# A change to a kernel

A Trainium2 kernel in raw Bass. Each change is traced through the code before it is run; then its result is given, and at the end why.

## The inputs

From the reference program:

~~~python
D_MODEL = 1024
BATCH = 1
SEQ = 1024
DEPTH = 1
DEC_BATCH = 8
DEC_SEQ = 1
PAST_LEN = 8192
PAGE_SIZE = 128
N_META = 16
MIX_WIDTH = D_MODEL
CONV_CH = MIX_WIDTH // 2
CONV_WIDTH = 3
RET_HEADS = 4
QK_DIM = (MIX_WIDTH // 2) // RET_HEADS
V_DIM = (MIX_WIDTH // 2) // RET_HEADS
RET_WIDTH = RET_HEADS * V_DIM
CHUNK = 128
D_FF = 4 * D_MODEL
ROPE_BASE = 10000.0
EPS = 1e-6
IN_WIDTHS = (CONV_CH, CONV_CH, CONV_CH, RET_HEADS * QK_DIM, RET_HEADS * QK_DIM, RET_WIDTH, RET_WIDTH)
IN_TOTAL = sum(IN_WIDTHS)
SPLITS = tuple(int(s) for s in np.cumsum(IN_WIDTHS)[:-1])
kernel_name = "hymba_conv_retention_decode_step"
_drawn_inputs = setup_inputs
def setup_inputs(seed: int = 0) -> dict:
    key = jax.random.key(seed)
    ks = jax.random.split(key, 16)
    f32 = jnp.float32
    return {
        "x_prompt": jax.random.normal(ks[0], (BATCH, SEQ, D_MODEL), f32),
        "x_sample": jax.random.normal(ks[1], (DEC_BATCH, DEC_SEQ, D_MODEL), f32),
        "cache_conv": jax.random.normal(ks[2], (DEPTH, DEC_BATCH, CONV_WIDTH - 1, CONV_CH), f32),
        "state_ret": 0.5 * jax.random.normal(ks[3], (DEPTH, DEC_BATCH, RET_HEADS, QK_DIM, V_DIM), f32),
        "meta_tokens": jax.random.normal(ks[4], (N_META, D_MODEL), f32),
        "norm_mix": 1.0 + 0.02 * jax.random.normal(ks[5], (DEPTH, D_MODEL), f32),
        "w_in": jax.random.normal(ks[6], (DEPTH, D_MODEL, IN_TOTAL), f32) * D_MODEL ** -0.5,
        "conv_w": jax.random.normal(ks[7], (DEPTH, CONV_WIDTH, CONV_CH), f32) * CONV_WIDTH ** -0.5,
        "w_out": jax.random.normal(ks[8], (DEPTH, MIX_WIDTH, D_MODEL), f32) * MIX_WIDTH ** -0.5,
        "norm_mlp": 1.0 + 0.02 * jax.random.normal(ks[9], (DEPTH, D_MODEL), f32),
        "w_up": jax.random.normal(ks[10], (DEPTH, D_MODEL, D_FF), f32) * D_MODEL ** -0.5,
        "w_down": jax.random.normal(ks[11], (DEPTH, D_FF, D_MODEL), f32) * D_FF ** -0.5,
        "norm_final": 1.0 + 0.02 * jax.random.normal(ks[12], (D_MODEL,), f32),
    }
def setup_inputs(seed=0):
    import zlib
    import numpy as np
    out = dict(_drawn_inputs(seed))
    spreads = {}
    factors = {'norm_mlp': 3.573, 'norm_final': 2.859}
    for name, (base, spread) in spreads.items():
        noise = np.random.default_rng([zlib.crc32(name.encode()), seed]).standard_normal(out[name].shape)
        drawn = base * np.exp(spread * noise) if base else spread * noise
        out[name] = __import__('jax').numpy.asarray(drawn.astype(out[name].dtype))
    for name, factor in factors.items():
        out[name] = (out[name] * factor).astype(out[name].dtype)
    return out
~~~

## The kernel

This version passes the check below. Parts that the changes do not touch are left out, as marked.

~~~python
from contextlib import ExitStack
import concourse.bass as bass
import numpy as np
from concourse import mybir
from concourse.alu_op_type import AluOpType as ALU
F32 = mybir.dt.float32
F32R = mybir.dt.float32r
ACT = mybir.ActivationFunctionType
P = 128
D = 1024
META = 16
SEQ = 1024
SAMPLES = 8
PAST = 8192
HEADS = 4
DFF = 4 * D
EPS = 1e-6
DK = 128
KT = D // P
PROMPT = META + SEQ
COLS = PROMPT + SAMPLES
XT = -(-COLS // P)
LAST = COLS - (XT - 1) * P
TAIL = PROMPT - (XT - 1) * P
# ... lines 25 to 28 left out
CH = D // 2
SCALE = float(DK) ** -0.5
U0, C0, B0, Q0, K0, V0, G0 = (4 * i for i in range(7))
GMIX, GMLP, CW, CACHE = 0, KT, 2 * KT, 2 * KT + 12
PROWS = CACHE + SAMPLES * 2 * 4
GAM, GAMP, GAMT, KDEC, KDECT = range(5)
# ... lines 35 to 40 left out
HALF = (COLS - META) // 2
TQ = HALF // 2
SEQ_OUT = [(n, l) for n in range(KT) for l in ((0, 1) if n < 4 else (1, 0))]
GROUPS = len(SEQ_OUT)
A_OP = ((0, 0), 1, (0, 1), 2, 0, (1, 1), 3)
BANK = (0, 1, 0, 1, 2, 1, 2)
STARTS = (True, True, False, False, True, False, False)
UNITS = DFF // P // 2
LASTU = UNITS - 1
BLOCKS = 8
# ... lines 51 to 58 stand in the diff
OF_STEP = (None, 1, 0, 3, 3, 2, 1)
FIRST_AT = (2, 3, 4, 6)
def cols(half):
    c0 = META + HALF * half
    return c0, c0 + HALF
# ... lines 64 to 69 left out
    return wide(t) if n < 2 else wide(t, CONV0) if n < 4 else narrow(t)
def narrow(t):
    return START[t], START[t] + TW
WARM = (7, 12)
AHEAD = {}
# ... lines 75 to 82 stand in the diff
    return P * i, min(P * i + P, COLS)
def program(nc, io):
    ctx = ExitStack()
    with ctx:
        place = [16512]
        def at(name, shape, dt, offset):
            return nc.alloc_sbuf_tensor_at(name, [P, *shape], dt, offset=offset)
# ... lines 90 to 94 left out
        def sem(name):
            return ctx.enter_context(nc.semaphore(name))
# ... lines 97 to 101 left out
        wv_hi = at("wv_hi", [KT, CH], F32R, y)
        wv_lo = at("wv_lo", [KT, CH], F32R, y + KT * CH * 4)
# ... lines 104 to 106 left out
        o = region(XT * CH * 4 + 4 * W4)
        v = at("v", [XT, CH], F32, o)
        k_rot = at("k_rot", [COLS], F32, o + XT * CH * 4)
        q_rot = at("q_rot", [COLS], F32, o + XT * CH * 4 + W4)
        cosr = at("cosr", [COLS], F32, o + XT * CH * 4 + 2 * W4)
        sinr = at("sinr", [COLS], F32, o + XT * CH * 4 + 3 * W4)
        OP = 4 * 4 * HALF
        y_hi = at("y_hi", [KT, 2, HALF], F32R, o)
# ... lines 115 to 122 left out
        x_raw = at("x_raw", [3, D], F32, t)
# ... lines 124 to 140 left out
        S = at("S", [P], F32, region(512))
# ... lines 142 to 148 left out
        small = at("small", [104], F32, region(416))
        eps = small[:, 0:1]
# ... lines 151 to 153 left out
        ssq_f, std_f, rstd_f = small[:, 96:98], small[:, 100:102], small[:, 102:104]
        c_tail = at("c_tail", [HEADS, 2 + SAMPLES], F32, region(160))
        z0 = rstd_at
        O_END = o + 4 * OP
        S_LAST = z0 + 4 * OP
        S_NEXT = S_LAST + 4 * 2 * HALF
        assert S_NEXT + 4 * HALF <= ident_at
        OP_HI = (z0, a + 2 * OP, a, y, z0 + 2 * OP, y + 2 * OP, o)
        OP_LO = (z0 + OP, a + 3 * OP, a + OP, y + OP, z0 + 3 * OP, y + 3 * OP, o + OP)
        b_hi = [at(f"b_hi{i}", [4, HALF], F32R, OP_HI[i]) for i in range(7)]
        b_lo = [at(f"b_lo{i}", [4, HALF], F32R, OP_LO[i]) for i in range(7)]
        h_sq = at("h_sq", [HALF], F32, O_END)
        ssq_h = at("ssq_h", [2, HALF], F32, S_LAST)
        r_all = at("r_all", [2, HALF], F32, S_LAST)
        b_one = at("b_one", [HALF], F32, S_NEXT)
# ... lines 169 to 173 left out
        up_s = [at(f"up_s{i}", [512], F32, p) for i, p in enumerate((S_NEXT, o2 + 12288, O_END, o2 + 12288 + 2176))]
        up_s0 = [up_s[0], at("up_f1", [512], F32, w), at("up_f2", [512], F32, w + 2048), up_s[3]]
        std_row = [at("std_row0", [2, TQ], F32, o2 + 12288), at("std_row1", [2, TQ], F32, O_END)]
        std_col = at("std_col", [12], F32, S_NEXT + 2080)
        h_in = at("h_in", [4, HALF], F32, w)
# ... lines 179 to 181 left out
        a1 = at("a1", [4, HALF], F32, o2)
# ... lines 183 to 185 left out
        m_hi = [[at(f"m_hi{p}_{j}", [2, HALF], F32R, mid_place(p, j, 0)) for j in range(7)] for p in range(2)]
        m_lo = [[at(f"m_lo{p}_{j}", [2, HALF], F32R, mid_place(p, j, 1)) for j in range(7)] for p in range(2)]
        m_raw = [[at(f"m_raw{p}_{j}", [2, HALF], F32, mid_place(p, j, 1)) for j in range(7)] for p in range(2)]
# ... lines 189 to 193 left out
            if n == 1:
                return SECOND[i]
            return FREE[(7 * (n - 2) + i) // 2] + 2048 * ((7 * (n - 2) + i) % 2)
        dn_hi = [[at(f"dn_hi{n}_{i}", [2, P], F32R, dn_place(n, i)) for i in range(7)] for n in range(4)]
        dn_lo = [[at(f"dn_lo{n}_{i}", [2, P], F32R, dn_place(n, i) + 1024) for i in range(7)] for n in range(4)]
# ... lines 199 to 205 stand in the diff
            return prm[:, GMLP + n:GMLP + n + 1]
        def acc(n, which):
            row, half = ACC[n][which]
            return hid[:, row, META + HALF * half:META + HALF * half + HALF]
        h_dram = nc.dram_tensor("h_dram", (P, KT, COLS - META), F32, kind="Internal").ap()
        s_dram = nc.dram_tensor("s_dram", (COLS - META,), F32, kind="Internal").ap()
        r_dram = nc.dram_tensor("r_dram", (COLS - META,), F32, kind="Internal").ap()
        m_dram = nc.dram_tensor("m_dram", (UNITS, P, 7, HALF), F32, kind="Internal").ap()
        pair = [ctx.enter_context(nc.psum_tensor(f"pair{i}", [P, 2, 512], F32)) for i in range(4)]
        bank = [pair[i // 2][:, i % 2, :] for i in range(8)]
        MAIN = bank[0:3]
        O_B, SC_B, KT_B, S_B, SMP_B = bank[3:8]
        XT_B = [(bank[3], bank[4]), (bank[5], bank[6])]
# ... lines 219 to 221 left out
        vs_out, state_in, vbc_in, gain_in = sem("vs_out"), sem("state_in"), sem("vbc_in"), sem("gain_in")
        state_out, S_out, conv_out = sem("state_out"), sem("S_out"), sem("conv_out")
        y_stored = [sem(f"y_stored{i}") for i in range(4)]
# ... lines 225 to 251 left out
        dn_done, dn_read = sem("dn_done"), sem("dn_read")
        mid_in, mid_high, mid_ready = [sem(f"mid_in{j}") for j in range(7)], sem("mid_high"), sem("mid_ready")
        h_back, closed, gathered = [sem(f"h_back{i}") for i in range(4)], sem("closed"), sem("gathered")
        fT_done, fsq_done, fstd_done, frstd_done, f_ready = (sem(n) for n in (
# ... lines 256 to 271 left out
        def half_bank(i):
            return bank[BANK[i]]
        def out_pair(gi):
            return pair[gi % 3 if gi < 12 else 3 if gi == 12 else (gi - 1) % 3]
        def final_bank(i):
            return pair[(3, 2, 3, 2, 3, 2, 1, 0, 3)[i]]
        def final_rows(i):
            l, c0, c1 = FINAL[i]
            return (c1 - c0) * (2 if l is None else 1)
# ... lines 281 to 284 left out
        def _(sp):
# ... lines 286 to 361 left out
            def store_row(q, j):
                which = (0, 6, 2).index(j)
# ... lines 364 to 391 left out
            def load_h(n, i):
                which = (1, 0, 3, 2)[i]
                f, l = n + 4 * (which // 2), which % 2
                if n:
                    sp.wait_ge(dn_read, 7 * (n - 1) + FIRST_AT[i])
                sp.dma_start(h_in[:, i, :], h_dram[:, f, HALF * l:HALF * l + HALF]).then_inc(h_back[i], 16)
# ... lines 398 to 426 left out
            for wi in range(NW):
                b, n = wi // 4, wi % 4
                if wi + 2 < NW:
# ... lines 430 to 436 left out
                        load_mid(7 * (b + 1) + j)
                if wi == 1:
                    store_sums(LASTU)
            sp.wait_ge(dn_done, 7 * (NW - 4))
# ... lines 441 to 456 stand in the diff
            sp.wait_ge(S_out, 16 * HEADS + 16)
        @block.gpsimd
        def _(pool):
            g = nc.gpsimd
            def gain(slot, loaded, gtile, ktiles=KT, k0=0):
                pool.wait_ge(raw_in[slot], loaded)
                wt = unit(slot, ktiles)
                gb = prm[:, gtile + k0:gtile + k0 + ktiles].unsqueeze(2).to_broadcast([P, ktiles, 1024 // ktiles])
                g.tensor_tensor(wt, wt, gb, ALU.mult).then_inc(w_gained, 1)
# ... lines 466 to 470 left out
            g.tensor_tensor(cosr[:, :], cosr[:, :], rstd_b[:, :], ALU.mult)
            g.tensor_tensor(sinr[:, :], sinr[:, :], rstd_b[:, :], ALU.mult).then_inc(rope_ready, 1)
            pool.wait_ge(w_ready, U_IN)
            g.memset(q_smp[:, :, :], 0.0).then_inc(qsmp_set, 1)
            def head(h, last):
                for n in range(INUNITS):
                    if n + 2 < INUNITS:
                        gain((n + 2) % 3, raw_loaded_in(h, n + 2), GMIX)
                    elif not last:
                        gain((n + 2) % 3, raw_loaded_in(h + 1, n + 2 - INUNITS), GMIX)
                    if n < 2:
                        for t in range(NT):
# ... lines 483 to 486 left out
                            g.tensor_tensor(dst[:, a0:a1], rot1[:, s, 0:a1 - a0], rot2[:, s, 0:a1 - a0], ALU.add).then_inc(rot_added, 1)
                    if n == 1:
# ... lines 489 to 491 left out
                        g.tensor_tensor(q_dec[:, 0:full].rearrange("p (c i) -> p c i", i=P),
                                        q_rot[:, 0:full].rearrange("p (c i) -> p c i", i=P),
                                        dec[:, bass.ds(h, 1), :].to_broadcast([P, XT - 1, P]), ALU.mult)
                        g.tensor_tensor(q_dec[:, full:full + TAIL].unsqueeze(1), q_rot[:, full:full + TAIL].unsqueeze(1),
                                        dec[:, bass.ds(h, 1), 0:TAIL], ALU.mult).then_inc(q_ready, 1)
                    if n == 2:
                        for t in range(NT):
                            pool.wait_ge(main_read, G_HEAD * h + (G_IN + NT * n + t + 1))
                            a0, a1 = unit_cols(n, t)
                            g.tensor_tensor(u_n[:, a0:a1], u_n[:, a0:a1], rstd_b[:, a0:a1], ALU.mult).then_inc(u_ready, 1)
                    if n == 4:
                        pool.wait_ge(conv_done, h + 1)
                        yc = y_raw[:, bass.ds(h, 1), META:COLS]
                        g.tensor_tensor(yc, yc, rstd_b[:, META:COLS].unsqueeze(1), ALU.mult).then_inc(gate_ready, 1)
# ... lines 506 to 508 left out
            def residual(n):
                g.tensor_tensor(hid[:, n, META:COLS], x_hi[:, n, META:COLS], x_lo[:, n, META:COLS], ALU.add).then_inc(xs_done, 1)
            def up_sum(u, i):
# ... lines 512 to 524 left out
                if i == 0:
                    g.tensor_tensor(sums[0][:, :], a21, a22, ALU.add).then_inc(up_sums, 1)
# ... lines 527 to 529 left out
                elif i == 2:
# ... lines 531 to 547 left out
            def down_sum(wi):
# ... lines 549 to 556 left out
                g.tensor_tensor(dn_s[0][:, :, :], a21, a22, ALU.add).then_inc(dn_sums, 1)
# ... lines 558 to 562 left out
            def down_low(wi, i):
                n = dn_slot(wi)
                src = dn_raw[wi % 2][:, 2 * A_OP[i][0] + A_OP[i][1], :, :] if i in (0, 2, 5) else dn_s[A_OP[i]][:, :, :]
                pool.wait_ge(dn_high, 7 * wi + i + 1)
                g.tensor_tensor(dn_lo[n][i][:, :, :], src, dn_hi[n][i][:, :, :], ALU.subtract).then_inc(dn_ready, 1)
            for wi in range(NW):
                down_sum(wi)
                for i in range(7):
# ... lines 571 to 577 stand in the diff
                    g.tensor_tensor(c, c, a1[:, n, c0:c1], ALU.add).then_inc(closed, 1)
# ... lines 579 to 594 stand in the diff
            def high(slot, dst_slot, used, dst=w_hi):
                if used is not None:
                    act.wait_ge(main_done, used)
                s.activation(dst[:, dst_slot, :], w_raw[:, slot, :], ACT.Copy).then_inc(w_high, 1)
            act.sem_inc(state_out, 16)
            act.sem_inc(S_out, 16)
            def x_high(i):
                c0, c1 = tok(i)
                for hf in range(2):
                    act.wait_ge(xT_done, 2 * i + hf + 1)
                    src = XT_B[i % 2][hf][:, :].rearrange("p (k c) -> p k c", c=P)[:, :, 0:c1 - c0]
                    s.activation(x_hi[:, 4 * hf:4 * hf + 4, c0:c1], src, ACT.Copy).then_inc(xhi_done, 1)
            for i in range(XT):
                rows = tok(i)[1] - tok(i)[0]
                if i != 1:
                    x_high(i)
                if i == 0:
# ... lines 612 to 614 left out
                    for u in range(U_IN):
                        act.wait_ge(raw_in[u], 16)
                        for k in (2 * u, 2 * u + 1):
                            ins = s.activation(wv_hi[:, k, :], unit(u, 2)[:, k % 2, :], ACT.Copy, scale=prm[:, GMIX + k:GMIX + k + 1])
                        ins.then_inc(w_high, 1)
                    x_high(1)
                act.wait_ge(x_in[i % 3], 16 * (i // 3 + 1) + 16 * (i % 3 == 0) + 16 * (i == XT - 1))
                s.activation(q_dec[0:rows, 0:D], x_raw[0:rows, i % 3, :], ACT.Square, accum_out=ssq_x[0:rows, i:i + 1]).then_inc(ssqx_done, 1)
# ... lines 623 to 625 left out
                s.activation(std_x[0:rows, i:i + 1], ssq_x[0:rows, i:i + 1], ACT.Sqrt, scale=1.0 / D, bias=eps[0:rows, :]).then_inc(stdx_done, 1)
# ... lines 627 to 629 left out
            act.dma_start(io["v_smp"], v[TAIL:LAST, XT - 1, :]).then_inc(vs_out, 16)
            def retention(h, step):
                if step:
                    c = step - 1
                    rows = P if c < XT - 1 else TAIL
                    act.wait_ge(o_done, 9 * h + c + 1)
                    s.activation(o_tok[0:rows, c, :], O_B[0:rows, 0:P], ACT.Copy)
                    s.activation(O_B[0:rows, P:2 * P], O_B[0:rows, 0:P], ACT.Square, accum_out=ms_o[0:rows, c:c + 1]).then_inc(o_read, 1)
                    act.wait_ge(o_read, 9 * h + c + 1)
                if step < XT:
                    c = step
                    rows = P if c < XT - 1 else TAIL
                    kd = KDEC if c < XT - 1 else KDECT
                    wait_alone(act, score_done, 9 * h + c + 1)
                    s.activation(k_tok[0:rows, c % 2, :], KT_B[0:rows, 0:P], ACT.Copy,
                                 scale=hsc[0:rows, bass.ds(h, 1), kd:kd + 1].rearrange("p a b -> p (a b)")).then_inc(ktok_ready, 1)
            def y_high(parts, l):
                c0, c1 = cols(l)
                for k0, k1 in parts:
                    ins = s.activation(y_hi[:, k0:k1, l, :], y_raw[:, k0:k1, c0:c1], ACT.Copy)
                ins.then_inc(yhi_done, 1)
            def head(h, last):
                for n in range(INUNITS):
# ... lines 653 to 657 left out
                    for t in range(NT):
# ... lines 659 to 661 left out
                        if j == 4:
                            act.wait_ge(rot_added, 6 * h + 3)
                            s.activation(k_smp, k_rot[:, PROMPT:COLS], ACT.Copy, scale=SCALE).then_inc(ksmp_ready, 1)
                            s.activation(v_tail[0:TAIL, :].unsqueeze(1), v[0:TAIL, XT - 1:XT, bass.ds(h * P, P)], ACT.Copy).then_inc(vtail_ready, 1)
                        if j == 5:
                            wait_alone(act, state_in, 16 * h + 16)
                            s.activation(state[:, :, :], state[:, :, :], ACT.Copy,
                                         scale=hsc[:, bass.ds(h, 1), GAM:GAM + 1].rearrange("p a b -> p (a b)")).then_inc(state_dec, 1)
# ... lines 670 to 778 left out
            def down_split(wi, i):
# ... lines 780 to 790 left out
                if i in (0, 2, 5):
                    act.wait_ge(dn_in[wi % 2], 64 * (wi // 2 + 1))
                    src = dn_raw[wi % 2][:, 2 * A_OP[i][0] + A_OP[i][1], :, :]
                else:
                    act.wait_ge(dn_sums, 4 * wi + A_OP[i] + 1)
                    src = dn_s[A_OP[i]][:, :, :]
                s.activation(dn_hi[n][i][:, :, :], src, ACT.Copy).then_inc(dn_high, 1)
            def mid_split(m):
                b, j = m // 7, m % 7
                act.wait_ge(mid_in[j], 16 * (b + 1))
                s.activation(m_hi[b % 2][j][:, :, :], m_raw[b % 2][j][:, :, :], ACT.Copy).then_inc(mid_high, 1)
            def squared(q, which):
                act.wait_ge(up_scaled, 4 * q + which + 1)
                x = (hid_half(0, 0), hid_half(6, 0), hid_half(2, 0), hid_half(3, 1))[which]
                s.activation(x, x, ACT.Square).then_inc(mid_set, 1)
# ... lines 806 to 808 left out
            for q in range(UNITS):
                for i in range(7):
                    if i == 0:
# ... lines 812 to 818 left out
                        s.activation(hid_half(0, 1).rearrange("p (t c) -> p t c", c=TQ), pair[0][:, :, 0:TQ], ACT.Copy).then_inc(s1_done, 1)
# ... lines 820 to 824 left out
                    if q == 0 and i == 2:
                        act.wait_ge(up_done, 3)
                        act.wait_ge(op_low[3], 1)
                        s.activation(hid_half(0, 0).rearrange("p (t c) -> p t c", c=TQ), pair[0][:, :, 0:TQ], ACT.Copy).then_inc(x_copied, 1)
# ... lines 829 to 847 left out
            for q, (b, n, ts) in enumerate(DN):
                for i in range(7):
# ... lines 850 to 853 left out
                    elif q < 8:
                        for wi, j in AHEAD.get(7 * q + i, ()):
                            down_split(wi, j)
                    elif q + 2 < NW:
                        down_split(q + 2, i)
                    if q == 0 and i == 3:
                        squared(LASTU, 3)
# ... lines 861 to 873 stand in the diff
            def low(slot, dst_slot, high_count, lo=w_lo, hi=w_hi):
                dve.wait_ge(w_high, high_count)
                d.tensor_tensor(lo[:, dst_slot, :], w_raw[:, slot, :], hi[:, dst_slot, :], ALU.subtract).then_inc(w_ready, 1)
            dve.sem_inc(y_ready, 3)
            d.memset(eps, EPS).then_inc(const_set, 1)
            d.memset(ones[:, :], 1.0).then_inc(const_set, 1)
            def read_v(i):
                rows = tok(i)[1] - tok(i)[0]
                gi = max(2 * i - 1, 0)
                dve.wait_ge(main_done, gi + 1)
                d.tensor_scalar(v[0:rows, i, :], MAIN[gi % 3][0:rows, :], rstd_x[0:rows, i:i + 1], None, ALU.mult).then_inc(main_read, 1)
# ... lines 885 to 889 left out
            def row_rms(i):
                rows = tok(i)[1] - tok(i)[0]
                dve.wait_ge(stdx_done, i + 1)
                d.reciprocal(rstd_x[0:rows, i:i + 1], std_x[0:rows, i:i + 1]).then_inc(rstdx_done, 1)
                dve.wait_ge(rstdx_done, i + 1)
                d.tensor_scalar(diag[0:rows, i % 2, 0:rows], ident[0:rows, 0:rows], rstd_x[0:rows, i:i + 1], None, ALU.mult).then_inc(diag_done, 1)
            dve.wait_ge(ident_in, 16)
            def x_low(i):
                c0, c1 = tok(i)
                for hf in range(2):
                    dve.wait_ge(xhi_done, 2 * i + hf + 1)
                    src = XT_B[i % 2][hf][:, :].rearrange("p (k c) -> p k c", c=P)[:, :, 0:c1 - c0]
                    d.tensor_tensor(x_lo[:, 4 * hf:4 * hf + 4, c0:c1], src, x_hi[:, 4 * hf:4 * hf + 4, c0:c1], ALU.subtract).then_inc(xlo_done, 1)
            for i in range(XT):
                if i != 1:
                    x_low(i)
                if i == 0:
                    for u in range(U_IN):
                        dve.wait_ge(w_high, u + 1)
                        for k in (2 * u, 2 * u + 1):
                            ins = d.scalar_tensor_tensor(out=wv_lo[:, k, :], in0=unit(u, 2)[:, k % 2, :], scalar=prm[:, GMIX + k:GMIX + k + 1],
                                                         in1=wv_hi[:, k, :], op0=ALU.mult, op1=ALU.subtract)
                        ins.then_inc(w_ready, 1)
# ... lines 913 to 928 left out
            def retention(h, step):
                if step:
# ... lines 931 to 936 left out
                    else:
                        dve.wait_ge(S_ready, 9 * h + c)
                        d.scalar_tensor_tensor(out=S[:, :], in0=S[:, :], scalar=hsc[:, bass.ds(h, 1), gp:gp + 1].rearrange("p a b -> p (a b)"),
                                               in1=S_B[:, 0:P], op0=ALU.mult, op1=ALU.add).then_inc(S_ready, 1)
                if step < XT:
                    c = step
                    rows = P if c < XT - 1 else TAIL
                    dve.wait_ge(score_done, 9 * h + c + 1)
                    d.tensor_tensor(s_msk[0:rows, c % 2, 0:rows].unsqueeze(1), SC_B[0:rows, 0:rows].unsqueeze(1), mask[0:rows, bass.ds(h, 1), 0:rows], ALU.mult).then_inc(masked, 1)
            def y_low(parts, l, count):
                c0, c1 = cols(l)
                dve.wait_ge(yhi_done, count)
                for k0, k1 in parts:
                    ins = d.tensor_tensor(y_lo[:, k0:k1, c0:c1], y_raw[:, k0:k1, c0:c1], y_hi[:, k0:k1, l, :], ALU.subtract)
# ... lines 951 to 1130 left out
            def split(x):
                return x.rearrange("p (t c) -> p t c", c=TQ)
# ... lines 1133 to 1163 left out
            for q in range(UNITS):
                yb, zb = pair[1][:, :, 0:TQ], pair[2][:, :, 0:TQ]
                for i in range(7):
# ... lines 1167 to 1169 left out
                    if i == 1:
                        dve.wait_ge(up_done, 7 * q + 2)
                        dve.wait_ge(s1_done, q + 1)
                        d.tensor_tensor(u2, yb, s1, ALU.add).then_inc(up_read, 1)
# ... lines 1174 to 1177 left out
                    if i == 3:
                        dve.wait_ge(up_done, 7 * q + 4)
                        d.tensor_tensor(u3, yb, s1, ALU.add).then_inc(up_read, 1)
                    if i == 4:
# ... lines 1182 to 1187 left out
                        d.tensor_tensor(b22, zb, u3, ALU.add).then_inc(up_read, 1)
                    if i == 5:
# ... lines 1190 to 1192 left out
                        d.tensor_tensor(b21, yb, s1, ALU.add).then_inc(up_read, 1)
                    if i == 6:
                        dve.wait_ge(up_done, 7 * q + 7)
                        d.tensor_tensor(b12, zb, u2, ALU.add).then_inc(up_read, 1)
# ... lines 1197 to 1207 left out
                    elif i >= 2:
                        mid_low(i - 2, 0)
                        mid_low(i - 2, 1)
                    if q == 0 and i == 3:
# ... lines 1212 to 1214 left out
                        d.reciprocal(std_col[0:86, :], std_col[0:86, :]).then_inc(rstd2_done, 1)
# ... lines 1216 to 1218 left out
                        scaled(0, 0)
                        scaled(0, 1)
                    if q == 0 and i == 6:
                        scaled(0, 2)
# ... lines 1223 to 1244 stand in the diff
                            dve.wait_ge(mid_sums, 4 * UNITS)
                        if i == 2:
                            dve.wait_ge(first_saved[LASTU % 2], stores(UNITS, LASTU % 2))
                        if i == 3:
# ... lines 1249 to 1252 left out
                    if i == 0:
                        to = split(a1[:, n, c0:c1])
                    else:
                        to = split(acc(n, OF_STEP[i])[:, c0:c1])
                    if i == 0 and b == 0:
                        d.tensor_copy(to, src).then_inc(dn_read, 1)
                    elif b == 0 and i in (1, 2, 3, 5):
                        k = (1, 2, 3, 5).index(i)
                        dve.wait_ge(h_back[k], 16 * n + 16)
                        d.tensor_tensor(to, src, split(h_in[:, k, :]), ALU.add).then_inc(dn_read, 1)
                    else:
                        if i == 4:
                            dve.wait_ge(dn_read, 7 * q + 4)
                        if q >= NW and i >= 5:
                            dve.wait_ge(closed, 3 * (q - NW + 4) + i - 4)
                        d.tensor_tensor(to, src, to, ALU.add).then_inc(dn_read, 1)
# ... lines 1269 to 1273 left out
                    if q == 1 and i < 4:
                        mid_sum(LASTU, i)
                    if b < BLOCKS - 1:
                        for back in (1, 2):
# ... lines 1278 to 1286 stand in the diff
            def three(out, pairs, waits=None, middle=None):
                for i, (sh, sl, mh, ml) in enumerate(pairs):
                    if waits and i in waits:
                        pe.wait_ge(*waits[i])
                    m_.matmul(out, sh, mh, start=i == 0, stop=False)
                    m_.matmul(out, sh, ml, start=False, stop=False)
                    ins = m_.matmul(out, sl, mh, start=False, stop=i == len(pairs) - 1)
                    if middle and i == len(pairs) // 2 - 1:
                        middle()
                return ins
            def transposes(i):
                c0, c1 = tok(i)
                rows = c1 - c0
# ... lines 1300 to 1302 left out
                for k in range(KT):
                    ins = m_.transpose(XT_B[i % 2][k // 4][:, P * (k % 4):P * (k % 4) + rows], x_raw[0:rows, i % 3, P * k:P * k + P], ident[0:rows, 0:rows])
                    if k % 4 == 3:
                        ins.then_inc(xT_done, 1)
# ... lines 1307 to 1323 left out
            def rms_columns(i):
                c0, c1 = tok(i)
                rows = c1 - c0
# ... lines 1327 to 1329 left out
                m_.matmul(MAIN[gi % 3][:, 0:rows], ones[0:rows, :], diag[0:rows, i % 2, 0:rows], start=True, stop=True).then_inc(main_done, 1)
# ... lines 1331 to 1350 left out
            def retention(h, step):
                if step:
# ... lines 1353 to 1355 left out
                    rows = TAIL if tail else P
# ... lines 1357 to 1378 left out
            def head(h, last):
                for n in range(INUNITS):
                    pe.wait_ge(w_ready, INUNITS * h + (U_IN + n + 1))
                    for t in range(NT):
# ... lines 1383 to 1398 left out
                        if j == 14:
                            pe.wait_ge(o_normed, h + 1)
                            pe.wait_ge(S_ready, 9 * h + 9)
                            for c in range(XT):
                                rows = P if c < XT - 1 else TAIL
                                dst = (SC_B, KT_B, S_B)[c // 4][:, P * (c % 4):P * (c % 4) + rows]
                                ins = m_.transpose(dst, o_tok[0:rows, c, :], ident[0:rows, 0:rows])
# ... lines 1406 to 1413 left out
            for h in range(HEADS):
                ins = m_.transpose(SMP_B[0:2 + SAMPLES, P * h:P * h + P], c_tail[:, h, :], ident[:, :])
            ins.then_inc(ctailT_done, 1)
            def out_group(gi):
# ... lines 1418 to 1430 left out
                for t in range(2):
                    for idx, k in enumerate(K_ORDER):
# ... lines 1433 to 1439 left out
                        ins = m_.matmul(to, sl, mh, start=False, stop=idx == KT - 1)
                ins.then_inc(main_done, 1)
            def row_sums(t):
# ... lines 1443 to 1446 left out
                for l in range(2):
                    ins = m_.matmul(pair[3][:, l, 0:TQ], ones[:, :], ssq_h[:, l, TQ * t:TQ * t + TQ], start=True, stop=True)
                ins.then_inc(sum_done, 1)
            for gi in range(GROUPS):
                out_group(gi)
            def product(to, shs, sls, mhs, mls, i):
                last = len(mhs) - 1
                more = not STARTS[i]
                for k in range(len(mhs)):
                    m_.matmul(to, shs[k], mhs[k], start=STARTS[i] and k == 0, stop=False, skip_group_check=more)
                    m_.matmul(to, shs[k], mls[k], start=False, stop=False, skip_group_check=more)
                    ins = m_.matmul(to, sls[k], mhs[k], start=False, stop=k == last, skip_group_check=more)
                return ins
            for q in range(UNITS):
                for i in range(7):
                    pe.wait_ge(up_ready, 7 * q + i + 1)
                    if i == 0:
                        if q == 0:
                            pe.wait_ge(h_done, GROUPS - 2)
                        elif q == 1:
# ... lines 1467 to 1469 left out
                    elif i == 2:
                        pe.wait_ge(s1_done, q + 1)
                    elif i in (1, 4) and q:
                        pe.wait_ge(up_read, 5 * q - (1 if i == 1 else 0))
                    elif i == 3:
                        pe.wait_ge(up_read, 5 * q + 1)
                    elif i >= 5:
# ... lines 1477 to 1482 left out
                            pe.wait_ge(h_done, GROUPS)
                    for t in range(2):
                        ins = product(pair[BANK[i]][:, t, 0:TQ], [up_hi[i][:, k, :] for k in range(4)], [up_lo[i][:, k, :] for k in range(4)],
                                      [b_hi[i][:, k, TQ * t:TQ * t + TQ] for k in range(4)], [b_lo[i][:, k, TQ * t:TQ * t + TQ] for k in range(4)], i)
# ... lines 1487 to 1504 stand in the diff
            for q, (b, n, ts) in enumerate(DN):
                wi = q if q < NW else q - 3
                for i in range(7):
                    pe.wait_ge(dn_ready, 7 * wi + i + 1)
                    pe.wait_ge(mid_ready, 14 * b + 2 * i + 2)
                    if i == 0:
                        if q:
                            pe.wait_ge(dn_read, 7 * q - 4)
                        else:
                            pe.wait_ge(up_scaled, 4 * LASTU + 1)
                    elif i in (1, 4):
                        if q:
                            pe.wait_ge(dn_read, 7 * q - (1 if i == 1 else 0))
                        else:
                            pe.wait_ge(up_read, 5 * UNITS - (1 if i == 1 else 0))
                    elif i < 4:
                        pe.wait_ge(dn_read, 7 * q + i - 1)
                    else:
# ... lines 1523 to 1534 stand in the diff
    inv = (f(1) / np.power(f(10000), np.arange(0, DK, 2, dtype=f) / f(DK))).astype(f)
    pos = np.concatenate([np.arange(PROMPT, dtype=f), np.full(SAMPLES, PAST, f)])
    ang = (pos[None, :] * inv[:, None]).astype(f)
    cos, sin = np.cos(ang).astype(f), np.sin(ang).astype(f)
# ... lines 1539 to 1543 left out
    for h, g in enumerate(gamma):
# ... lines 1545 to 1561 left out
_OUTS = {
    "y_prompt": (1, SEQ, D),
    "y_sample": (SAMPLES, 1, D),
    "new_conv_prompt": (1, 1, 2, CH),
    "new_ret_prompt": (1, 1, HEADS, DK, DK),
    "new_conv_sample": (1, SAMPLES, 2, CH),
    "new_ret_sample": (1, SAMPLES, HEADS, DK, DK),
}
def kernel(**inputs):
# ... lines 1571 to 1573 left out
    arrays, io = {}, {}
# ... lines 1575 to 1578 left out
    for name, a in arrays.items():
        io[name[:-5]] = nc.dram_tensor(name, a.shape, mybir.dt.from_np(a.dtype), kind="ExternalInput").ap()
    for name, shape in _OUTS.items():
        io[name] = nc.dram_tensor(name + "_dram", shape, F32, kind="ExternalOutput").ap()
    io["v_smp"] = nc.dram_tensor("v_smp_dram", (SAMPLES, CH), F32, kind="Internal").ap()
# ... lines 1584 to 1586 left out
~~~

## The check

Each version is built for the chip and then run in the instruction-level simulator with its race detector on. The run must end, and the outputs must be finite and agree with the reference within bounds. A version can fail by a data race, a semaphore race, a deadlock, NaN or inf, wrong values, a read of memory that it has not written, or a refusal by the build. The simulator fills memory that was never written with NaN and refuses most reads of bytes that still belong to an earlier tile. The race detector takes semaphore waits and drains, with what follows from them, as order. Queue order serves between TensorE's matmuls and transposes, except in the row-tile case below; on another engine it does not order a compute instruction's write after an earlier compute instruction's read, whatever the distance. It also counts as data races, when nothing orders them, two engines on one PSUM bank and 32-partition quadrant, reads included; two matmuls from different row tiles of one tiling mode into one bank and quadrant; and two Pool instructions in which different Q7 cores both read or both write the same 16 partitions, the cores being counted from each operand's start partition. A wait on an engine's compute instruction covers its earlier compute instructions. Most reads of SBUF or PSUM bytes last written under another tensor's name are refused, padding included.

## Change 1, to the kernel above

~~~diff
--- before.py
+++ after.py
@@ -51,8 +51,10 @@
 DN = [(b, n, (0, 1)) for b in range(BLOCKS) for n in range(4 if b < BLOCKS - 1 else 1)] + [(BLOCKS - 1, n, (t,)) for t in range(2) for n in range(1, 4)]
 ND = len(DN)
 NW = 4 * BLOCKS
-FINAL_AT = {(NW, 3): 0, (NW + 1, 0): 1, (NW + 1, 5): 2, (NW + 2, 3): 3}
-NORM_AT = {(NW + 1, 1): 0, (NW + 1, 3): 1, (NW + 2, 1): 2, (NW + 2, 6): 3}
+FINAL_AT = {(NW, 2): 0, (NW, 5): 1, (NW + 1, 2): 2, (NW + 1, 5): 3, (NW + 2, 1): 4}
+NORM_AT = {(NW, 5): (0, 0), (NW, 6): (0, 1), (NW + 1, 2): (1, 0), (NW + 1, 3): (1, 1), (NW + 1, 5): (2, 0), (NW + 1, 6): (2, 1),
+           (NW + 2, 1): (3, 0), (NW + 2, 2): (3, 1), (NW + 2, 4): (4, 0), (NW + 2, 5): (4, 1)}
+EARLY_AT = (NW + 2, 4)
 def dn_slot(wi):
     return wi - NW + 4 if wi >= NW - 2 else 1 if wi > 4 and wi % 2 else 0
 ACC = [[(4, 1), (5, 1), (6, 1), (7, 1)], [(0, 1), (7, 0), (1, 1), (2, 1)], [(0, 0), (3, 1), (1, 0), (2, 0)], [(3, 0), (4, 0), (5, 0), (6, 0)]]
@@ -75,8 +77,15 @@
 for _wi in range(5, 10):
     for _i in range(7):
         AHEAD.setdefault(min(28 + (28 * (_wi - 5) + 4 * _i) // 5 + 1, 55), []).append((_wi, _i))
-FINAL = [(l, c, c + P) for l in range(2) for c in (0, P)] + [(0, 256, 384), (None, 496, HALF), (0, 384, 496), (1, 256, 384), (1, 384, 496)]
-REST = 5
+EDGE = (0, 2 * P + 4, HALF)
+FINAL = [(l, c, c + P) for l in range(2) for c in (0, P)] + [(None, 2 * P, EDGE[1]), (0, EDGE[1], 388), (1, EDGE[1], 388), (1, 388, HALF), (0, 388, HALF)]
+REST, FIRST_LATE, LAST_TILE = 4, 5, 8
+EARLY_F, LATE_F = (0, 1, 2, 4, 5, 6), (3, 7)
+Y_FREE = {4: 1, 5: 1, 6: 1, 7: 1, 8: 3}
+def dn_cols(ts):
+    return (0, HALF) if len(ts) == 2 else (EDGE[ts[0]], EDGE[ts[0] + 1])
+def final_count(i):
+    return i + 1 + (i >= FIRST_LATE)
 def chunk_step(half):
     return half - 15 if 15 <= half <= 15 + XT else None
 def tok(i):
@@ -199,7 +208,8 @@
         gain_f = at("gain_f", [D], F32, FREE[11])
         y_out = [at(f"y_out{s}", [D], F32, FREE[(12, 13, 9, 10)[s]]) for s in range(4)]
         sq_f = at("sq_f", [2, 512], F32, S_LAST)
-        rest_f = at("rest_f", [KT, 2 * (HALF - 496)], F32, O_END)
+        ssq_p, eps_p = small[:, 98:99], small[:, 99:100]
+        rest_f = at("rest_f", [KT, 2 * (EDGE[1] - 2 * P)], F32, O_END)
         def hid_half(n, l):
             return hid[:, n, META + HALF * l:META + HALF * l + HALF]
         def gain_at(n):
@@ -441,16 +451,22 @@
             sp.dma_start(gain_f[:, :], io["norm_final"].unsqueeze(0).to_broadcast([P, D])).then_inc(gain_in, 16)
             for i, (l, c0, c1) in enumerate(FINAL):
                 sp.wait_ge(f_ready, i + 1)
-                y = y_out[i % 4]
-                if l is not None:
+                y, n = y_out[i % 4], c1 - c0
+                if l is None:
+                    for half in range(2):
+                        r0 = HALF * half + c0
+                        sp.dma_start(io["y_prompt"][0, r0:r0 + n, :], y[n * half:n * half + n, :]).then_inc(y_stored[i % 4], 16)
+                elif i == LAST_TILE:
+                    for f in range(2):
+                        sp.wait_ge(f_ready, i + 1 + f)
+                        sp.dma_start(io["y_prompt"][0, c0:c1, CH * f:CH * f + CH], y[:, CH * f:CH * f + CH]).then_inc(y_stored[i % 4], 16)
+                elif l and c1 == HALF:
+                    sp.dma_start(io["y_prompt"][0, HALF + c0:SEQ, :], y[0:n - SAMPLES, :]).then_inc(y_stored[i % 4], 16)
+                    sp.dma_start(io["y_sample"].rearrange("b s d -> (b s) d"), y[n - SAMPLES:n, :]).then_inc(y_stored[i % 4], 16)
+                else:
                     r0 = HALF * l + c0
-                    sp.dma_start(io["y_prompt"][0, r0:r0 + c1 - c0, :], y[0:c1 - c0, :]).then_inc(y_stored[i % 4], 16)
-                else:
-                    n = c1 - c0
-                    sp.dma_start(io["y_prompt"][0, c0:c1, :], y[0:n, :]).then_inc(y_stored[i % 4], 16)
-                    sp.dma_start(io["y_prompt"][0, HALF + c0:SEQ, :], y[n:2 * n - SAMPLES, :]).then_inc(y_stored[i % 4], 16)
-                    sp.dma_start(io["y_sample"].rearrange("b s d -> (b s) d"), y[2 * n - SAMPLES:2 * n, :]).then_inc(y_stored[i % 4], 16)
-            for i, count in enumerate((3, 4, 2, 2)):
+                    sp.dma_start(io["y_prompt"][0, r0:r0 + n, :], y[0:n, :]).then_inc(y_stored[i % 4], 16)
+            for i, count in enumerate((5, 2, 2, 3)):
                 sp.wait_ge(y_stored[i], 16 * count)
             sp.wait_ge(conv_out, 48)
             sp.wait_ge(state_out, 16 * HEADS + 16)
@@ -571,7 +587,7 @@
                     down_low(wi, i)
             def close(q):
                 b, n, ts = DN[q]
-                c0, c1 = TQ * ts[0], TQ * (ts[-1] + 1)
+                c0, c1 = dn_cols(ts)
                 for which, seen in ((2, 1), (1, 2), (3, 5)):
                     pool.wait_ge(dn_read, 7 * q + (seen if q >= NW else 7))
                     c = acc(n, which)[:, c0:c1]
@@ -579,16 +595,13 @@
             def gather(n):
                 for which in range(4):
                     l = which % 2
-                    g.tensor_copy(rest_f[:, n + 4 * (which // 2), 20 * l:20 * l + 20], acc(n, which)[:, 496:HALF]).then_inc(gathered, 1)
+                    g.tensor_copy(rest_f[:, n + 4 * (which // 2), 4 * l:4 * l + 4], acc(n, which)[:, 2 * P:EDGE[1]]).then_inc(gathered, 1)
             for q in range(NW - 4, ND):
                 close(q)
                 if q == NW:
-                    pool.wait_ge(closed, 3)
-                    gather(0)
-                if q >= NW:
-                    pool.wait_ge(dn_read, 7 * q + 7)
-                    pool.wait_ge(closed, 3 * (q - NW + 5))
-                    gather(DN[q][1])
+                    pool.wait_ge(closed, 12)
+                    for n in range(4):
+                        gather(n)
         @block.scalar
         def _(act):
             s = nc.scalar
@@ -861,13 +874,21 @@
                     if q == 0 and i == 0:
                         mid_split(6)
             for i in range(len(FINAL)):
-                rows = final_rows(i)
-                act.wait_ge(fT_done, i + 1)
-                s.activation(sq_f[0:rows, :, :], final_bank(i)[0:rows, :, :], ACT.Square, accum_out=ssq_f[0:rows, i % 2:i % 2 + 1]).then_inc(fsq_done, 1)
-                act.wait_ge(fsq_done, i + 1)
+                rows, count = final_rows(i), final_count(i)
+                fs = 0
+                if i == FIRST_LATE:
+                    fs = 3 * P
+                    act.wait_ge(fT_done, i + 1)
+                    s.activation(sq_f[:, :, 0:fs], final_bank(i)[:, :, 0:fs], ACT.Square, accum_out=ssq_p).then_inc(fsq_done, 1)
+                act.wait_ge(fT_done, count)
+                s.activation(sq_f[0:rows, :, fs:CH], final_bank(i)[0:rows, :, fs:CH], ACT.Square, accum_out=ssq_f[0:rows, i % 2:i % 2 + 1]).then_inc(fsq_done, 1)
+                act.wait_ge(fsq_done, count)
                 if i >= 2:
-                    act.wait_ge(frstd_done, i - 1)
-                s.activation(std_f[0:rows, i % 2:i % 2 + 1], ssq_f[0:rows, i % 2:i % 2 + 1], ACT.Sqrt, scale=1.0 / D, bias=eps[0:rows, :]).then_inc(fstd_done, 1)
+                    act.wait_ge(frstd_done, final_count(i - 2))
+                if i == FIRST_LATE:
+                    act.wait_ge(frstd_done, i + 1)
+                s.activation(std_f[0:rows, i % 2:i % 2 + 1], ssq_f[0:rows, i % 2:i % 2 + 1], ACT.Sqrt, scale=1.0 / D,
+                             bias=(eps_p if i == FIRST_LATE else eps)[0:rows, :]).then_inc(fstd_done, 1)
         @block.vector
         def _(dve):
             d = nc.vector
@@ -1223,22 +1244,35 @@
                         scaled(0, 3)
             def split(x):
                 return x.rearrange("p (t c) -> p t c", c=TQ)
-            def final_norm(i):
-                rows = final_rows(i)
-                dve.wait_ge(fstd_done, i + 1)
-                d.reciprocal(rstd_f[0:rows, i % 2:i % 2 + 1], std_f[0:rows, i % 2:i % 2 + 1]).then_inc(frstd_done, 1)
-                dve.wait_ge(frstd_done, i + 1)
-                if i == 0:
-                    dve.wait_ge(gain_in, 16)
-                if i >= 4:
-                    dve.wait_ge(y_stored[i % 4], 16 * (i // 4))
-                d.scalar_tensor_tensor(out=y_out[i % 4][0:rows, :].rearrange("p (h c) -> p h c", h=2), in0=final_bank(i)[0:rows, :, :],
-                                       scalar=rstd_f[0:rows, i % 2:i % 2 + 1], in1=gain_f[0:rows, :].rearrange("p (h c) -> p h c", h=2),
-                                       op0=ALU.mult, op1=ALU.mult).then_inc(f_ready, 1)
+            def final_norm(i, part=None):
+                rows, j = final_rows(i), i % 2
+                if part != 1:
+                    dve.wait_ge(fstd_done, i + 1)
+                    d.reciprocal(rstd_f[0:rows, j:j + 1], std_f[0:rows, j:j + 1]).then_inc(frstd_done, 1)
+                    dve.wait_ge(frstd_done, final_count(i))
+                    if i == 0:
+                        dve.wait_ge(gain_in, 16)
+                    if i >= 4:
+                        dve.wait_ge(y_stored[i % 4], 16 * Y_FREE[i])
+                if part is None:
+                    d.scalar_tensor_tensor(out=y_out[i % 4][0:rows, :].rearrange("p (h c) -> p h c", h=2), in0=final_bank(i)[0:rows, :, :],
+                                           scalar=rstd_f[0:rows, j:j + 1], in1=gain_f[0:rows, :].rearrange("p (h c) -> p h c", h=2),
+                                           op0=ALU.mult, op1=ALU.mult).then_inc(f_ready, 1)
+                else:
+                    f0, f1 = CH * part, CH * part + CH
+                    ins = d.scalar_tensor_tensor(out=y_out[i % 4][0:rows, f0:f1], in0=final_bank(i)[0:rows, part, :], scalar=rstd_f[0:rows, j:j + 1],
+                                                 in1=gain_f[0:rows, f0:f1], op0=ALU.mult, op1=ALU.mult)
+                    if part or i == LAST_TILE:
+                        ins.then_inc(f_ready, 1)
+            def first_sums():
+                dve.wait_ge(fsq_done, FIRST_LATE + 1)
+                d.tensor_scalar(eps_p, ssq_p, 1.0 / D, EPS, ALU.mult, ALU.add).then_inc(frstd_done, 1)
             for q, (b, n, ts) in enumerate(DN):
-                c0, c1 = TQ * ts[0], TQ * (ts[-1] + 1)
+                c0, c1 = dn_cols(ts)
+                def split(x):
+                    return x.unsqueeze(1) if len(ts) == 1 else x.rearrange("p (t c) -> p t c", c=TQ)
                 for i in range(7):
-                    src = half_bank(i)[:, 0:TQ].unsqueeze(1) if len(ts) == 1 else pair[BANK[i]][:, :, 0:TQ]
+                    src = half_bank(i)[:, 0:c1 - c0].unsqueeze(1) if len(ts) == 1 else pair[BANK[i]][:, :, 0:TQ]
                     dve.wait_ge(dn_done, 7 * q + i + 1)
                     if (b, n) == (0, 2):
                         if i == 1:
@@ -1278,9 +1312,12 @@
                             if i - back in mid_step(n):
                                 mid_low(7 * (b + 1) + mid_step(n)[i - back], back - 1)
                     if (q, i) in NORM_AT:
-                        final_norm(NORM_AT[(q, i)])
-            for i in range(4, len(FINAL)):
+                        final_norm(*NORM_AT[(q, i)])
+            first_sums()
+            for i in range(FIRST_LATE, LAST_TILE):
                 final_norm(i)
+            for part in range(2):
+                final_norm(LAST_TILE, part)
         @block.tensor
         def _(pe):
             m_ = nc.tensor
@@ -1487,18 +1524,23 @@
                     ins.then_inc(up_done, 1)
                     if q == 0 and i < 2:
                         row_sums(i)
-            def final_transposes(i):
+            def final_transposes(i, fs=range(KT), early=False):
                 l, c0, c1 = FINAL[i]
-                pe.wait_ge(closed, 12 if i < 4 else 21)
-                if i == 4:
+                if early:
+                    pe.wait_ge(closed, 18)
+                    pe.wait_ge(dn_read, 7 * (ND - 1))
+                else:
+                    pe.wait_ge(closed, 12 if i < FIRST_LATE else 21)
+                if i == FIRST_LATE and not early:
                     pe.wait_ge(dn_read, 7 * ND)
+                    pe.wait_ge(fsq_done, FIRST_LATE + 1)
                 if i in (2, 3, 4, 5):
                     pe.wait_ge(f_ready, i - 1)
                 elif i == 8:
                     pe.wait_ge(f_ready, 5)
                 if i == REST:
                     pe.wait_ge(gathered, 16)
-                for f in range(KT):
+                for f in fs:
                     src = rest_f[:, f, :] if l is None else acc(f % 4, 2 * (f // 4) + l)[:, c0:c1]
                     ins = m_.transpose(final_bank(i)[0:final_rows(i), f // 4, P * (f % 4):P * (f % 4) + P], src, ident[:, :])
                 ins.then_inc(fT_done, 1)
@@ -1523,12 +1565,16 @@
                         pe.wait_ge(dn_read, 7 * q + i - 1)
                     wn = dn_slot(wi)
                     for t in ts:
-                        ins = product(half_bank(i)[:, 0:TQ] if len(ts) == 1 else pair[BANK[i]][:, t, 0:TQ], [dn_hi[wn][i][:, k, :] for k in range(2)], [dn_lo[wn][i][:, k, :] for k in range(2)],
-                                      [m_hi[b % 2][i][:, k, TQ * t:TQ * t + TQ] for k in range(2)], [m_lo[b % 2][i][:, k, TQ * t:TQ * t + TQ] for k in range(2)], i)
+                        c0, c1 = dn_cols(ts) if len(ts) == 1 else (TQ * t, TQ * t + TQ)
+                        ins = product(half_bank(i)[:, 0:c1 - c0] if len(ts) == 1 else pair[BANK[i]][:, t, 0:TQ], [dn_hi[wn][i][:, k, :] for k in range(2)], [dn_lo[wn][i][:, k, :] for k in range(2)],
+                                      [m_hi[b % 2][i][:, k, c0:c1] for k in range(2)], [m_lo[b % 2][i][:, k, c0:c1] for k in range(2)], i)
                     ins.then_inc(dn_done, 1)
                     if (q, i) in FINAL_AT:
                         final_transposes(FINAL_AT[(q, i)])
-            for i in range(4, len(FINAL)):
+                    if (q, i) == EARLY_AT:
+                        final_transposes(FIRST_LATE, EARLY_F, True)
+            final_transposes(FIRST_LATE, LATE_F)
+            for i in range(FIRST_LATE + 1, len(FINAL)):
                 final_transposes(i)
 def tables():
     f = np.float32
~~~

### Trace

1. Hunks in diff order.
 - Schedule: `FINAL_AT`, `NORM_AT` (now in halves) and `EARLY_AT` are set anew.
 - Tiles: `EDGE`, `FINAL`, `REST`, `FIRST_LATE`, `LAST_TILE`, `Y_FREE`, `dn_cols` and `final_count`.
 - SBUF: `ssq_p`, `eps_p` are small[98], small[99]; `rest_f` shrinks.
 - SP: store branches, `f_ready` waits, `y_stored` totals (5,2,2,3).
 - Pool: `close` columns; `gather` is called once, at q=NW.
 - ACT: tile 5 is squared in two pieces; counts are shifted.
 - DVE: `final_norm` in parts, `first_sums`, and `split` redefined per q.
 - PE: `final_transposes` early and late; single-t products use `dn_cols`.

2. Shapes. COLS=16+1024+8=1048, HALF=516, TQ=258, EDGE=(0,260,516). FINAL is 0:(0,0,128), 1:(0,128,256), 2:(1,0,128), 3:(1,128,256), 4:(None,256,260), 5:(0,260,388), 6:(1,260,388), 7:(1,388,516), 8:(0,388,516). Each half is covered exactly once. `final_rows` gives 128, and 8 for tile 4. `rest_f` is [8,8]; gather fills columns 4l..4l+4 at f=n+4*(which//2), so all 64 are written.

3. DN. NW=32: q=28 is (7,0,both), q=29..31 are n=1..3 with t=0, q=32..34 are n=1..3 with t=1, and ND=35. The single products span 260 or 256 fp32 columns, within a 512-column bank. DVE reads the same `c1 - c0` columns; both `src` and `to` are [P,1,c1-c0]. For two-t q, the new `split` is the old formula. The helpers called at b<7 run with len(ts)=2, so a captured `split` would not change for them.

4. Does gather read finished data without its old `dn_read` wait? It reads columns 256..260 of n=0..3, all belonging to q=28..31. close(31) waits dn_read≥7*31+7=224, which covers every DVE write there, and `pool.wait_ge(closed, 12)` covers Pool's own adds. Pool runs close(32) first, whose adds touch columns 260 and up. PE's tile 4 waits `gathered, 16`, exactly 4×4.

5. PE tiles 0..4 wait closed≥12. Columns 0..256 are final then, by the chain of step 4, while DVE at q≥32 writes columns 260..516 of those rows. The accesses are disjoint.

6. Early transposes of tile 5, after (34,4), with f=0,1,2,4,5,6, so n=0,1,2. n=1 and n=2 end at q=32 and q=33. closed≥18 covers close(33), and dn_read≥238 covers DVE's additions at q=33, i=5,6, which come after the closes. DVE works on n=3 meanwhile. The late f=3,7 wait closed≥21 and dn_read≥245. Sound.

7. PSUM banks. Singles use bank 0..2, that is pair 0 and the first half of pair 1. Tiles 0..5 go to pairs 3,2,3,2,3,2. Pair 2's last product reads (q=28) are behind closed≥12. Tile 2 waits f_ready≥1, tile 3 ≥2, tile 4 ≥3, tile 5 ≥4, and tile 8 ≥5. `f_ready` rises only at part 1, so both halves are read by then, and ACT's Square came earlier in that chain. Tiles 6 and 7 take pairs 1 and 0 after dn_read≥245.
 The new hazard: ACT squares columns 0:384 of pair 2 while PE writes 384:512 in the same two banks. The Trainium skill's PSUM page says engines collide per bank and quadrant even at different addresses. `pe.wait_ge(fsq_done, FIRST_LATE + 1)`, value 6, orders the late writes after that first Square.

8. Counts. fT_done: tiles 0..4 give 1..5, early 6, late 7, tiles 6..8 give 8..10. ACT waits 6, then final_count(5)=7, and on to 10. fsq_done follows the same numbers. frstd_done: reciprocals 0..4 give 5, first_sums 6, tile 5 gives 7, then 8, 9, 10; DVE waits `final_count(i)`, the same. fstd_done rises once per tile. f_ready: 8 after tiles 0..7, then 9 and 10 for the halves of tile 8; SP waits 9 and 10.

9. Small tiles under reuse. Does Square(7) overwrite ssq_f[1] while Sqrt(5) reads it? Between them ACT waits fsq_done≥8, Square(6)'s increment, later on ACT than Sqrt(5), so it is covered. Square(6) against Sqrt(4): ACT waited frstd_done≥6, and first_sums follows reciprocal(4), which waited fstd_done≥5. std_f is guarded by frstd_done≥final_count(i-2). rstd_f: reciprocals 2..5 come after f_ready of tile i-2 through PE; reciprocal(6) follows the wait frstd_done≥7, an instruction after tile 4's multiply; 7 and 8 likewise. Successive sq_f writes have a fsq_done wait between tiles, and tile 5's pieces are disjoint.

10. Arithmetic of tile 5: eps_p = ssq_p/D+EPS, then sqrt(ssq_f/D+eps_p). All 1024 features are counted once. DVE writes eps_p before frstd_done 6, which ACT waits for. Both are slices of `small`, so the name is the same. Lines 151 to 153 are left out; the printed users of 96:104 leave 98:100 free.

11. Deadlock trial.
 - (32,2) needs closed 12, which needs only q≤31. DVE (32,5) needs fstd 1, after PE (32,2).
 - PE (33,2) needs f_ready 1 from DVE (32,6). PE (33,5) needs f_ready 2 from DVE (33,3).
 - PE (34,1) needs f_ready 3 from DVE (33,6), which needs closed 17 from close(33), after gather, which waits for nothing later. PE (34,4) needs f_ready 4 from DVE (34,2), fed by earlier products.
 - DVE (34,4) needs fstd 5 from PE (34,1).
 - At the end ACT's frstd 6 comes from first_sums, which needs fsq 6 from the early piece. No cycle.

12. Stores. Slot 0: tile 0 one, tile 4 two, tile 8 two, so 5; slots 1 and 2 get 2 each; slot 3 gets 1+2=3. These match. Y_FREE[8]=3 waits 48 when exactly three stores have been issued, since tile 8's wait for f_ready 9. Rows: tile 4 stores 256..260 and 772..776; tile 6 stores 776..904; tile 7 stores 904..1024 plus 8 samples (120+8). In tile 8, SP reads the first half while DVE writes the second: disjoint.

13. y_out is written somewhat earlier than before: slot 3 at (34,1). Its place is FREE[10]. The dn tiles for n=2,3 reach only FREE[(7+6)//2]=FREE[6]. Other users of FREE[9..13] are in left-out lines, which leaves a remaining doubt. sq_f keeps its closed≥12 guard, and rest_f starts at the same address, smaller, with its first write after close(32) as before.

14. Weighing: no fault is found in the printed lines. The riskiest access is the late transposes into pair 2 beside ACT's first Square, closed by the fsq_done≥6 wait; next is the earlier writing of y_out. The forecast is that the version passes.

Verdict before the run: it passes the check (chance of passing: 86 in 100).

### Result

The version passed the check. It also gave the right result on a Trainium2 chip.

## Why change 1 passed

A near version failed with a data race:

~~~text
PsumBankConflict: PSUM bank conflict (core 0): PE WRITE(pair2) and the earlier Activation READ(pair2) both use PSUM bank 4, partitions 0-31, and nothing orders them: the earlier instruction is Activation instruction #779 and engine PE is only synchronized with Activation instructions through #778.
Prior Instruction I-4423 : ACT Activation wait:S[fT_done]>=6 out=[dt.float32@sq_f_245_set:[[1024, 128], [512, 2], [1, 384]], dt.float32@small_89_set+98:[[104, 128], [1, 1]]] in=[dt.float32@pair2_set:[[1024, 128], [512, 2], [1, 384]], 0, 1, 0] func=ActivationFunctionType.Square  update:S[fsq_done]++1
[cut]
~~~

From that version to this one:

~~~diff
--- before.py
+++ after.py
@@ -1534,4 +1534,5 @@
                 if i == FIRST_LATE and not early:
                     pe.wait_ge(dn_read, 7 * ND)
+                    pe.wait_ge(fsq_done, FIRST_LATE + 1)
                 if i in (2, 3, 4, 5):
                     pe.wait_ge(f_ready, i - 1)
~~~

Tile 5 goes to `pair[2]` in two installments. The early one writes f=0,1,2,4,5,6, so columns 0:384 of both banks. ACT then squares `final_bank(i)[:, :, 0:fs]` with fs=384, and `final_transposes(FIRST_LATE, LATE_F)` fills 384:512 of the same two banks.

Disjoint columns do not help. The check, and the Trainium skill's PSUM page, count two engines on one bank and 32-partition quadrant as a conflict, reads included.

What keeps it right is `pe.wait_ge(fsq_done, FIRST_LATE + 1)`. Tiles 0 to 4 bring `fsq_done` to 5 and ACT's first piece brings it to 6, so no late write starts before that read ends.

The near version lacks exactly this line. Its message names the pair: PE's write to pair2 against the Square I-4423, which waits `fT_done` 6 and reads [512, 2] by [1, 384]. They meet in bank 4, with PE synchronized with Activation only through #778 and not #779. The other late waits, `closed` 21, `dn_read` 245 and `f_ready` 4, do not follow ACT's Square.

The second Square piece waits `fT_done` 7, raised by the late transposes, and tiles 6, 7 and 8 use pairs 1, 0 and 3, so `pair[2]` sees no later PE write.

The trace in hindsight. The forecast was right. Step 7 decided it: it names ACT's read and PE's late write in the same two banks and closes them with the `fsq_done` wait at 6, the line whose absence gave the near version's message.

Two false phrases. Step 1: "`gather` is called once, at q=NW"; it is called four times there, for n=0..3, as step 4's 4×4=16 needs. Step 7: "`f_ready` rises only at part 1"; tile 8 raises it at both parts and tiles 5 to 7 in one whole multiply, as step 8 counts.

Step 13 rested on left-out users of `FREE[9..13]`, and step 10 on unprinted users of `small`; the pass shows no fault from either in this version.

To carry over. When one tile's PSUM writes are split so that another engine reads the first part early, check that the later writes wait for that read if they fall in the same bank and 32-partition quadrant, even at disjoint columns.
